# A change to a kernel

A Trainium2 kernel in raw Bass. Each change is traced through the code before it is run; then its result is given, and at the end why.

## The inputs

From the reference program:

~~~python
D_MODEL = 1024
BATCH = 1
SEQ = 256
DEPTH = 2
HEAD_DIM = 64
BRANCH_WIDTH = D_MODEL
N_BRANCH = 3
SSM_INNER = BRANCH_WIDTH
SSM_HEAD_DIM = 64
SSM_HEADS = SSM_INNER // SSM_HEAD_DIM
SSM_GROUPS = 4
SSM_HEADS_PER_GROUP = SSM_HEADS // SSM_GROUPS
SSM_STATE = 128
SSM_CONV_DIM = SSM_INNER + 2 * SSM_GROUPS * SSM_STATE
CONV_WIDTH = 4
SSD_CHUNK = 128
SWA_HEADS = BRANCH_WIDTH // HEAD_DIM
SWA_KV_HEADS = 4
SWA_GROUP = SWA_HEADS // SWA_KV_HEADS
SWA_WINDOW = 128
SWA_BLOCK = 128
FOX_HEADS = BRANCH_WIDTH // HEAD_DIM
FOX_BLOCK = 128
ROPE_THETA = 10000.0
NORM_EPS = 1e-6
IN_SIZES = (SSM_CONV_DIM, SSM_INNER, SSM_HEADS,
            SWA_HEADS * HEAD_DIM, SWA_KV_HEADS * HEAD_DIM, SWA_KV_HEADS * HEAD_DIM, BRANCH_WIDTH,
            FOX_HEADS * HEAD_DIM, FOX_HEADS * HEAD_DIM, FOX_HEADS * HEAD_DIM, FOX_HEADS, BRANCH_WIDTH,
            N_BRANCH * D_MODEL)
N_IN = sum(IN_SIZES)
DEPTH_2 = 1
MEM_LEN = 256
SSM_WIDTH = 512
SSM_GROUP = 16
SSM_STATE_2 = 64
def setup_inputs(seed=0):
    out = dict(first_inputs(seed))
    for name, value in second_inputs(seed + 1).items():
        if name != "x":
            out[name + "_2"] = value
    return out
def setup_inputs(seed=0):
    import zlib
    import numpy as np
    out = dict(_drawn_inputs(seed))
    spreads = {}
    factors = {'sinks': 3.731,
     'g_mem_2': 8.0,
     'lam_re_2': 64.0,
     'log_dt_2': 173.504,
     'c_im_2': 28.816,
     'g_q_2': 26.126,
     'g_k_2': 35.378,
     'g_qm_2': 6.594,
     'g_km_2': 7.961,
     'b_group_2': 52.976,
     'b_expert_2': 36.951,
     'lam_im_2': 8.0,
     'b_re_2': 8.0,
     'b_im_2': 8.0,
     'c_re_2': 8.0,
     'w_glu_2': 4.385,
     'g_ffn_2': 6.909}
    for name, (base, spread) in spreads.items():
        noise = np.random.default_rng([zlib.crc32(name.encode()), seed]).standard_normal(out[name].shape)
        drawn = base * np.exp(spread * noise) if base else spread * noise
        out[name] = __import__('jax').numpy.asarray(drawn.astype(out[name].dtype))
    for name, factor in factors.items():
        out[name] = (out[name] * factor).astype(out[name].dtype)
    return out
~~~

## The kernel

This version passes the check below. Parts that the changes do not touch are left out, as marked.

~~~python
from contextlib import ExitStack
from dataclasses import dataclass
import numpy as np
import concourse.bass as bass
from concourse import mybir
F32 = mybir.dt.float32
F32R = mybir.dt.float32r
BF16 = mybir.dt.bfloat16
I32 = mybir.dt.int32
ALU = mybir.AluOpType
ACT = mybir.ActivationFunctionType
AX = mybir.AxisListType.X
ADD, SUB, MUL, MAX, MIN = ALU.add, ALU.subtract, ALU.mult, ALU.max, ALU.min
P = 128
D = 1024
S = 256
T = S // P
KD = D // P
# ... lines 19 to 23 left out
LAYERS = 2
AHEAD = 3
PK = 2
CH = 512
# ... lines 28 to 33 stand in the diff
KVH = 4
# ... lines 35 to 41 left out
EXP, FF = 32, 512
NGRP, EPG = 4, 8
MORE = 3
# ... lines 45 to 48 left out
RING, LOOK = 8, 6
# ... lines 50 to 57 left out
UNITS = [(t, h) for t in range(T) for q in range(0, HEADS, 4) for h in (q, q + 1)]
# ... lines 59 to 69 left out
    for _ in main:
        pass
def run(steps):
    for _ in steps:
        pass
def idle(n):
    for _ in range(n):
# ... lines 77 to 82 left out
    def __call__(self, sem, by=1):
# ... lines 84 to 87 left out
        self.engine, self.sem, self.n = engine, sem, {}
        self.last = None
    def did(self, inst, sem=None, value=None):
        sem = self.sem if sem is None else sem
        if value is None:
            value = self.n.get(sem.name, 0) + 1
        self.n[sem.name] = value
        inst.then_inc(sem, 1)
        self.last = (sem, value)
    def prev(self):
        sem, value = self.last
        self.engine.wait_ge(sem, value)
class Banks:
    def __init__(self, slots):
        self.slots, self.at = slots, 0
# ... lines 103 to 117 left out
class Chunk:
    name: tuple
    lhs: tuple
    src: object
    n_k: int
    n: int
    out: str
    dst: object = None
    scale: object = None
    bias: object = None
    first: bool = False
# ... lines 129 to 134 stand in the diff
        starts = {}
        def sb(name, cols, dt=F32):
            starts[name] = -(-nc.sbuf_base // 32) * 32
            return ctx.enter_context(nc.sbuf_tensor(name, [P, cols], dt))
        def over_tile(name, cols, tile, skip=0, dt=F32R):
            return nc.alloc_sbuf_tensor_at(name, [P, cols], dt, offset=starts[tile] + 4 * skip)
        def sem(name):
            return ctx.enter_context(nc.semaphore(name))
        own_act, own_dve, own_pool = sem("act"), sem("dve"), sem("pool")
        in_consts, in_x, in_rows, in_mem, in_pos = (sem("in_" + n) for n in ("consts", "x", "rows", "mem", "pos"))
# ... lines 145 to 163 stand in the diff
        m_hi, m_lo, m_used = sem("m_hi_made"), sem("m_lo_made"), sem("m_used")
# ... lines 165 to 171 stand in the diff
        y_hi, y_lo = sb("y_hi", KD * S, F32R), sb("y_lo", KD * S, F32R)
        merged = sb("merged", T * D)
        R = [sb(f"r{i}", T * D) for i in range(11)]
# ... lines 175 to 181 stand in the diff
        maskbf = sb("masks_bf16", 3 * P, BF16)
# ... lines 183 to 186 left out
        ident, upto, ones_gt = consts[:, 0:128], consts[:, 128:256], consts[:, 256:512]
        ones, above = consts[:, 256:384], consts[:, 384:512]
        causal01 = consts[:, 128:256]
        causal_mask, window_mask = maskbf[:, 0:P], maskbf[:, P:3 * P]
        def tok(ap):
            return ap.rearrange("p (t c) -> p t c", t=T)
# ... lines 193 to 196 left out
        hT = tuple(by_k(a[:, :], KD) for a in (h_hi, h_lo))
        yT = tuple(by_k(a[:, :], KD) for a in (y_hi, y_lo))
        h_all, y_all = (by_k(over_tile(n + "_all", KD * S, n + "_hi", 0, F32)[:, :], KD) for n in ("h", "y"))
        at = [0]
# ... lines 201 to 211 stand in the diff
        es_b = stat(T * HEADS)
# ... lines 213 to 227 left out
        COLS1, COLS2 = d["cols_at"][0:2], d["cols_at"][2]
        ROWS1, ROWS2 = d["rows_at"][0:2], d["rows_at"][2]
        scaled_splits = [0]
        def split(tag, src, pair, n_k, ready=None, heads=None, col0=None, whole=False):
            scaled_splits[0] += col0 is not None and not whole
            return Split(tag, src, pair, n_k, ready, heads, col0, scaled_splits[0], whole)
        def cols_of(tag, w, c0, n, dst3, dcol, kind="plain", scale=None, lhs=hT, whole=False):
            got = []
            for o in range(0, n, CH):
                m = min(CH, n - o)
                got.append(Chunk((tag, o // CH), lhs, w[:, c0 + o:c0 + o + m], KD, m, kind,
                                 dst=lambda t, o=o, m=m: dst3[:, t, dcol + o:dcol + o + m], scale=scale, whole=whole))
            return got
        def mix_of(tag, y3, n_k, wg, wp, bias, first, lhs=None, **ready):
# ... lines 242 to 257 left out
        xbc = [tok(R[0][:, :]), tok(R[1][:, :])]
        za, kvb, qb, zb = tok(R[2][:, :]), tok(R[7][:, 0:D]), tok(R[6][:, :]), tok(R[8][:, :])
        cq, ck, cv, zc = (tok(R[i][:, :]) for i in range(4))
        y_a, y_b, y_c = (tok(R[i][:, :]) for i in (5, 8, 3))
# ... lines 262 to 272 left out
        q_rot = tok(R[9][:, :])
# ... lines 274 to 291 stand in the diff
                              gb[:, g0 + i * D:g0 + (i + 1) * D], i == 0, **ready)
# ... lines 293 to 310 left out
        def mix2(i, tag, y, wup, first=False, **ready):
            return mix_of((tag, 2), y, 4, w2[:, GATES2 + i * D:GATES2 + (i + 1) * D], d[wup], None, first, **ready)
        e2["memory"] = mix2(1, "dsa", y_dsa, "w_up_dsa", True, heads="dsa")
        e2["ssm"] = mix2(2, "mem", y_m, "w_up_mem", heads="mem")
# ... lines 315 to 333 stand in the diff
            return 8 if x == 0 else UNITS_OF if x < BLOCKS else 4
        def unit_halves(u):
            tiles = w_halves + [(y_hi, y_lo), (y_hi, y_lo), (h_hi, h_lo), (h_hi, h_lo)]
            hi, lo = tiles[u % RING]
# ... lines 338 to 345 left out
        ht = [tok(over_tile(f"ht_{n}", T * D, f"r{2 + i}")[:, :]) for i, n in enumerate(("hi", "lo"))]
        xt = [tuple(by_k(over_tile(f"xt_{n}{i}", KD * 2 * P, f"r{4 + 2 * i + j}")[:, :], KD) for j, n in enumerate(("hi", "lo"))) for i in range(2)]
# ... lines 348 to 356 left out
        both = bias_rows[0][:, 0:144].rearrange("p (q e) -> p q e", q=2 * T)
# ... lines 358 to 363 left out
        row_i = bias_rows[1][:, 4:4 + 2 * PAIRS].bitcast(I32)
# ... lines 365 to 375 stand in the diff
        @block.tensor
        def tensor_program(e):
            nx = Awaited()
            bulk, work, mixed, ssm_banks = Banks([0, 1, 2, 3]), Banks([4, 5, 6]), Banks([7]), Banks([4, 5, 6, 7])
            n_piece, n_used, n_bias = [0], [0], [0]
            def take(ring, key):
                b = ring.turn()
                uses[b] += 1
                if uses[b] > 1:
                    e.wait_ge(drained[b], uses[b] - 1)
                acc[key] = (b, uses[b])
                return b, banks[b]
            def await_drained(key):
                b, n = acc[key]
                e.wait_ge(drained[b], n)
# ... lines 391 to 409 left out
            def product(out_, stat_pair, mov_pair, first, last, shared=False):
                (sh, sl), (mh, ml) = stat_pair, mov_pair
                e.matmul(out_, sh, mh, start=first, stop=False, skip_group_check=shared)
                e.matmul(out_, sh, ml, start=False, stop=False, skip_group_check=shared)
                return e.matmul(out_, sl, mh, start=False, stop=last, skip_group_check=shared)
            def next_piece():
                n = n_piece[0]
                n_piece[0] += 1
                e.wait_ge(w_lo, n + 1)
                return (n,) + halves(n)
# ... lines 420 to 428 left out
            def dense(chunks):
                for c in chunks:
                    if c.split is not None:
# ... lines 432 to 446 stand in the diff
                            for k in range(PK):
# ... lines 448 to 460 left out
            def attention(tag, units, heads, dv, hs, keys_of, scores, v_of, p_buf, pT_buf):
                per_bank = min(CH // dv, heads)
                filled = {}
                for i in range(len(units) + 2):
# ... lines 465 to 480 left out
                    if i >= 2:
# ... lines 482 to 485 left out
                        for j in range(2):
# ... lines 487 to 498 left out
                            if filled[g] == per_bank:
                                done.then_inc(full[b], 1)
                    yield
            def mamba(l):
# ... lines 503 to 508 stand in the diff
                transposes(("b_tok", l), [bcT[:, g, 0:P] for g in range(GROUPS)])
                yield
                yield
                e.wait_ge(adt_ready, l + 1)
# ... lines 513 to 553 left out
            def window(l):
# ... lines 555 to 561 left out
                def scores(h, t, dst):
                    keys, par = (t + 1) * P, HD * (h % 2)
# ... lines 564 to 568 left out
                yield
# ... lines 570 to 593 stand in the diff
            def prepare():
                yield
                e.wait_ge(normed_made, nx(normed_made, T))
# ... lines 597 to 793 left out
        def vector_program(v):
# ... lines 795 to 797 left out
            def await_full(key):
                b, n = acc[key]
                v.wait_ge(full[b], n)
                return b, n, banks[b]
            def await_drained(key):
                b, n = acc[key]
                v.wait_ge(drained[b], n)
            def tt(out_, a, b, op, sem=None, value=None):
                o.did(v.tensor_tensor(out_, a, b, op), sem, value)
            def ts(out_, a, s1, s2, op0, op1=None, sem=None, value=None):
                o.did(v.tensor_scalar(out_, a, s1, s2, op0) if op1 is None else v.tensor_scalar(out_, a, s1, s2, op0, op1), sem, value)
            def stt(out_, a, s1, b, op0, op1, sem=None, value=None):
                o.did(v.scalar_tensor_tensor(out_, a, s1, b, op0, op1), sem, value)
# ... lines 811 to 833 left out
            def do_split(s):
# ... lines 835 to 847 left out
                for g in range(len(groups) + 1):
                    if g < len(groups):
                        k = groups[g][2]
                        b, n, bank = await_full(("split", s.tag, g))
                        if g >= 2:
                            v.wait_ge(split_made, 4 * s.order - 5 + g)
                        tt(by_k(scratch[2 + g % 2][:, 0:w * P], w), by_k(bank[:, 0:w * P], w), bc(small_cols[:, s.col0 + k:s.col0 + k + w], P), MUL, drained[b], n)
                    if g:
                        hi, lo = groups[g - 1][1]
# ... lines 857 to 863 stand in the diff
                        v.wait_ge(tanh_made, nx(tanh_made))
# ... lines 865 to 883 left out
            n_piece, n_fed = [0], [0]
# ... lines 885 to 890 left out
            def dense(chunks):
# ... lines 892 to 901 stand in the diff
                stt(r, x, -1.0, x, MUL, MAX, abs_made)
                v.wait_ge(exp_abs, nx(exp_abs))
# ... lines 904 to 920 left out
            def mamba(l):
                col = COLS1[l]
                for half in range(2):
# ... lines 924 to 939 left out
                    v.wait_ge(tanh_made, nx(tanh_made))
                    ts(R[3 + half][:, :], R[3 + half][:, :], 0.5, 0.5, MUL, ADD)
                    o.prev()
                    tt(R[half][:, :], R[half][:, :], R[3 + half][:, :], MUL, conv_ready)
# ... lines 944 to 950 stand in the diff
                stt(dt, dtr, 0.0, dt, MAX, ADD)
                o.prev()
                v.wait_ge(a_made, l + 1)
# ... lines 954 to 1020 left out
            def attention(tag, units, heads, dv, hs, keys_of, before, y3, stats_of, sink=None, gated=False):
                mx_all, sum_all = stats_of
                per_bank = min(CH // dv, heads)
                filled = {}
                for i in range(len(units) + 2):
                    if i < len(units):
                        t, h0 = units[i]
                        before(i, t, h0)
                        b, n, bank = await_full(("sc", tag, i))
                        c = t * heads + h0
                        mx = mx_all[:, c:c + hs + 1:hs]
                        o.did(v.tensor_reduce(mx, bank[:, 0:2 * keys_of(t)].rearrange("p (h k) -> p h k", h=2), AX, MAX))
                        o.prev()
                        if sink is not None:
                            tt(mx, mx, sink[:, h0:h0 + hs + 1:hs], MAX)
                            o.prev()
                        ts(mx, mx, -1.0, None, MUL, sem=max_made)
                    if i >= 2:
                        t, h0 = units[i - 2]
                        for j in range(2):
                            g = (t, (h0 + j * hs) // per_bank)
                            filled[g] = filled.get(g, 0) + 1
                            if filled[g] == per_bank:
                                first = g[1] * per_bank
                                finish(tag, g, t, first, i - 2, heads, dv, per_bank, y3, mx_all, sum_all, sink, gated)
                    yield
# ... lines 1047 to 1070 left out
            def window(l):
                await_drained(((("kv", l), 0), 1))
                for t in range(T):
# ... lines 1074 to 1076 left out
                    rope(k_dup[:, t, :, 0, :], kvb[:, t, 0:256].rearrange("p (g c) -> p g c", g=KVH), cosT[:, t, :], sinT[:, t, :],
# ... lines 1078 to 1107 stand in the diff
                o.prev()
# ... lines 1109 to 1461 left out
            def moe():
# ... lines 1463 to 1506 left out
                for t in range(T):
# ... lines 1508 to 1510 left out
                    o.prev()
# ... lines 1512 to 1522 stand in the diff
                weave(dense(L[l]["forget"]), forget(l), n_pieces(L[l]["forget"]), FORGET)
# ... lines 1524 to 1546 left out
        def scalar_program(a):
# ... lines 1548 to 1552 left out
            def await_full(key):
                b, n = acc[key]
                a.wait_ge(full[b], n)
                return b, banks[b]
            def await_drained(key):
                b, n = acc[key]
                a.wait_ge(drained[b], n)
# ... lines 1560 to 1580 left out
            def do_split(s):
# ... lines 1582 to 1587 left out
                for g, (hi, lo), k in groups_of(s):
                    if s.col0 is None:
                        b, bank = await_full(("split", s.tag, g))
                        a.copy(hi, by_k(bank[:, 0:w * P], w)).then_inc(half_made, 1)
                    else:
# ... lines 1593 to 1598 stand in the diff
                        if c.scale is None:
                            a.copy(c.dst(t), bank[:, 0:c.n]).then_inc(drained[b], 1)
                        else:
                            a.mul(c.dst(t), bank[:, 0:c.n], c.scale).then_inc(drained[b], 1)
# ... lines 1603 to 1626 left out
            def dense(chunks):
# ... lines 1628 to 1637 stand in the diff
                b, bank = await_full(key)
                a.copy(dst, bank).then_inc(drained[b], 1)
            def copy_blocks(key, yT_, n_k):
                w = min(4, n_k)
                for g in range(T * n_k // w):
                    t, k = divmod(g * w, n_k)
                    b, bank = await_full(key + (g,))
                    a.copy(yT_[:, k:k + w, t * P:(t + 1) * P], by_k(bank[:, 0:w * P], w)).then_inc(drained[b], 1)
            def exp_of_abs(r):
                a.wait_ge(abs_made, nx(abs_made))
                a.activation(r, r, ACT.Exp, scale=-1.0).then_inc(exp_abs, 1)
# ... lines 1649 to 1654 stand in the diff
                    yield
                for g in range(4):
                    t, k = divmod(4 * g, KD)
                    b, bank = await_full(("x_tok", l, g))
                    a.copy(x_tok[:, t, k * P:(k + 4) * P], bank[:, :]).then_inc(drained[b], 1)
# ... lines 1660 to 1685 left out
            def attention(tag, units, heads, dv, hs, keys_of, p_buf, pT_buf, stats_of, sink=False):
                mx_all, sum_all = stats_of
                per_bank = min(CH // dv, heads)
                filled = {}
                for i in range(len(units) + 2):
                    if i < len(units):
                        t, h0 = units[i]
                        keys, c = keys_of(t), t * heads + h0
                        a.wait_ge(max_made, nx(max_made))
                        b, bank = await_full(("sc", tag, i))
                        for j in range(2):
                            done = a.activation(p_buf[i % 2][:, j * keys:(j + 1) * keys], bank[:, j * keys:(j + 1) * keys], ACT.Exp,
                                                bias=mx_all[:, c + j * hs:c + j * hs + 1], accum_out=sum_all[:, c + j * hs:c + j * hs + 1])
                        done.then_inc(drained[b], 1)
                    if 1 <= i <= len(units):
                        n = 2 * keys_of(units[i - 1][0])
                        b, bank = await_full(("pt", tag, i - 1))
                        a.copy(pT_buf[(i - 1) % 2][:, 0:n], bank[:, 0:n]).then_inc(drained[b], 1)
                    if i >= 2 and sink:
                        t, h0 = units[i - 2]
                        for j in range(2):
                            g = (t, (h0 + j * hs) // per_bank)
                            filled[g] = filled.get(g, 0) + 1
                            if filled[g] == per_bank:
                                c = t * heads + g[1] * per_bank
                                a.wait_ge(sink_sum, nx(sink_sum))
                                a.activation(es_b[:, c:c + per_bank], es_b[:, c:c + per_bank], ACT.Exp).then_inc(sink_exp, 1)
                    yield
            p_4, pT_4 = [R[4][:, 0:CH], R[4][:, CH:2 * CH]], [R[4][:, 2 * CH:3 * CH], R[4][:, 3 * CH:4 * CH]]
            p_9, pT_9 = [R[9][:, 0:CH], R[9][:, CH:2 * CH]], [R[9][:, 2 * CH:3 * CH], R[9][:, 3 * CH:4 * CH]]
            def window(l):
# ... lines 1717 to 1722 left out
                yield from attention(("b", l), UNITS, HEADS, HD, 2, lambda t: (t + 1) * P, p_4, pT_4, att["b"], sink=True)
# ... lines 1724 to 1729 stand in the diff
                yield from attention(("c", l), UNITS, HEADS, HD, 2, lambda t: (t + 1) * P, p_4, pT_4, att["c"])
                yield
            def sin_cos(sn, cs, x, tmp):
                a.wait_ge(angle_made, nx(angle_made))
# ... lines 1734 to 1841 left out
            a.wait_ge(in_consts, 32)
            a.wait_ge(in_x, 32)
            for l in range(LAYERS):
                if l:
# ... lines 1846 to 1851 stand in the diff
                weave(dense(L[l]["forget"]), forget(l), n_pieces(L[l]["forget"]), FORGET)
# ... lines 1853 to 1870 left out
            moe()
# ... lines 1872 to 1877 stand in the diff
                tmc = R[8][:, D:2 * D].rearrange("p (a i c) -> p a i c", a=2, i=4)
# ... lines 1879 to 1908 left out
            def moe():
                for t in range(T):
                    g.wait_ge(ht_hi_made, t + 1)
                    g.tensor_tensor(by_k(ht[1][:, t, :], KD), apart(normed3[:, t, :], KD), by_k(ht[0][:, t, :].bitcast(F32), KD), SUB).then_inc(ht_lo_made, 1)
# ... lines 1913 to 1923 stand in the diff
                    n_fed[0] += 1
                    if n >= 6 + n_halved:
# ... lines 1926 to 1941 stand in the diff
            def load_rows(l):
# ... lines 1943 to 1945 left out
                r0 = ROWS1[l]
# ... lines 1947 to 1961 left out
            def ssm():
# ... lines 1963 to 1967 left out
                for k in range(4):
# ... lines 1969 to 1974 left out
                    if k == 1:
                        s.wait_ge(states_ready, 2)
# ... lines 1977 to 1988 stand in the diff
                else:
                    weave(dense(L[l]["last"]), prepare(), n_pieces(L[l]["last"]), PREPARE)
            r0 = ROWS2["small"]
# ... lines 1992 to 2032 left out
                s.dma_start(out[t * P:(t + 1) * P, :], x3[:, t, :]).then_inc(stored, 16)
# ... lines 2034 to 2040 stand in the diff
# ... lines 2041 to 2051 left out
    c[:, 1056:1064] = np.arange(8, 0, -1)
# ... lines 2053 to 2058 stand in the diff
    from concourse.bass_utils import run_bass_kernel_spmd as run
# ... lines 2060 to 2062 left out
    cols, at = [], []
# ... lines 2064 to 2075 left out
    rows, rat = [], []
    def addr(v):
        r0 = sum(len(x) for x in rows)
# ... lines 2079 to 2098 left out
    arrays = {"x": a["x"][0], "w_in": a["w_in"], "w_proj": a["w_proj"], "w_out": a["w_out"],
              "consts": shape_constants(), "cols": np.concatenate(cols, 1), "rows": np.concatenate(rows)[None, :],
# ... lines 2101 to 2106 stand in the diff
        arrays[n] = a[n + "_2"][0]
    feed, d = {}, {}
    for n, v in arrays.items():
        v = np.ascontiguousarray(v)
# ... lines 2111 to 2116 stand in the diff
    r = run(nc, [feed], core_ids=[0])
    return r.results[0]["out_x"].reshape(1, S, D)
~~~

## The check

Each version is built for the chip and then run in the instruction-level simulator with its race detector on. The run must end, and the outputs must be finite and agree with the reference within bounds. A version can fail by a data race, a semaphore race, a deadlock, NaN or inf, wrong values, a read of memory that it has not written, or a refusal by the build. The simulator fills memory that was never written with NaN and refuses most reads of bytes that still belong to an earlier tile.

## Change 1, to the kernel above

~~~diff
--- before.py
+++ after.py
@@ -28,6 +28,7 @@
 EPS = 1e-6
 NEG = -1e30
 XBC, ZA, DT, KV, ZB = 0, 2048, 3072, 4112, 4624
+NARROW = 32
 QB, CQ, CK, CV, CF, CZ, GATES = 3088, 5648, 6672, 7696, 8720, 8736, 9760
 N_IN = GATES + 3 * D
 HEADS, HD = 16, 64
@@ -129,6 +130,7 @@
     split: object = None
     needs: object = None
     whole: bool = False
+    pk: int = PK
 def build(nc, d, out):
     ctx = ExitStack()
     with ctx:
@@ -145,19 +147,20 @@
         in_rows2, in_final, in_glu, in_router, stored = (sem(n) for n in ("in_rows2", "in_final", "in_glu", "in_router", "stored"))
         in_raw = [sem(f"in_raw{i}") for i in range(6)]
         in_bias = [sem(f"in_bias{i}") for i in range(2)]
+        in_gates, gates_stored = sem("in_gate_bias"), sem("gate_bias_stored")
         in_quarter = [sem(f"in_quarter{i}") for i in range(2)]
         w_hi, w_lo, w_used, bias_used = sem("w_hi_made"), sem("w_lo_made"), sem("w_used"), sem("bias_used")
         full = [sem(f"full{i}") for i in range(8)]
         drained = [sem(f"drained{i}") for i in range(8)]
-        squares_summed, rs_guess, tanh_made, half_made, exp_abs, a_made, sink_exp, ya_squared, exp_soft, trig_made, dt5_made, rad_made, gelu_tanh, glu_tanh, gate_silu = (
-            sem(n) for n in ("squares_summed", "rs_guess", "tanh_made", "half_made", "exp_abs", "a_made", "sink_exp", "ya_squared", "exp_soft",
+        squares_summed, rs_guess, tanh_made, half_made, gates_hi, cum_made, exp_abs, a_made, sink_exp, ya_squared, exp_soft, trig_made, dt5_made, rad_made, gelu_tanh, glu_tanh, gate_silu = (
+            sem(n) for n in ("squares_summed", "rs_guess", "tanh_made", "half_made", "gates_hi_made", "cum_made", "exp_abs", "a_made", "sink_exp", "ya_squared", "exp_soft",
                              "trig_made", "dt5_made", "rad_made", "gelu_tanh", "glu_tanh", "gate_silu"))
         var_made, abs_made, max_made, sink_sum, conv_made, ya_made, soft_in, angle_made, rad_in, gelu_in, scaled_made = (
             sem(n) for n in ("var_made", "abs_made", "max_made", "sink_sum", "conv_made", "ya_made", "soft_in", "angle_made", "rad_in", "gelu_in", "scaled_made"))
-        masks_made, normed_made, split_made, conv_ready, adt_ready, xds_ready, lhs_ready, m_ready = (
-            sem(n) for n in ("masks_made", "normed_made", "split_made", "conv_ready", "adt_ready", "xds_ready", "lhs_ready", "m_ready"))
-        y_a_ready, rope_ready, bias_mat, merged_ready, rot_ready, sel_ready, y_dsa_done, heads_ready, v_ready, states_ready, gelu_ready, y_ssm_done = (
-            sem(n) for n in ("y_a_ready", "rope_ready", "bias_mat", "merged_ready", "rot_ready", "sel_ready", "y_dsa_done", "heads_ready",
+        masks_made, gates_lo, normed_made, split_made, conv_ready, adt_ready, xds_ready, lhs_ready, m_ready = (
+            sem(n) for n in ("masks_made", "gates_lo_made", "normed_made", "split_made", "conv_ready", "adt_ready", "xds_ready", "lhs_ready", "m_ready"))
+        y_a_ready, rope_ready, lf_ready, merged_ready, rot_ready, sel_ready, y_dsa_done, heads_ready, v_ready, states_ready, gelu_ready, y_ssm_done = (
+            sem(n) for n in ("y_a_ready", "rope_ready", "lf_ready", "merged_ready", "rot_ready", "sel_ready", "y_dsa_done", "heads_ready",
                              "v_ready", "states_ready", "gelu_ready", "y_ssm_done"))
         quarter_scaled, quarter_used, x_final = sem("quarter_scaled"), sem("quarter_used"), sem("x_final")
         in_moe = [sem(f"in_moe{i}") for i in range(6)]
@@ -165,7 +168,7 @@
         in_gain, ht_hi_made, ht_lo_made, mask_ready, slots_ready = (sem(n) for n in ("in_gain", "ht_hi_made", "ht_lo_made", "mask_ready", "slots_ready"))
         more_ready, hid_hi_made = (sem(n) for n in ("more_ready", "hid_hi_made"))
         scattered, in_y = ([sem(f"{n}{i}") for i in range(2)] for n in ("scattered", "in_y"))
-        consts = sb("consts", 1408)
+        consts = sb("consts", 1280)
         small_cols = sb("small_cols", d["cols"].shape[1])
         x_t = sb("x", T * D)
         h_hi, h_lo = sb("h_hi", KD * S, F32R), sb("h_lo", KD * S, F32R)
@@ -175,7 +178,8 @@
         w_raw = sb("w_raw", 6 * PK * CH)
         w_halves = [(sb(f"w_hi{i}", PK * CH, F32R), sb(f"w_lo{i}", PK * CH, F32R)) for i in range(4)]
         bias_rows = [sb(f"bias{i}", CH) for i in range(2)]
-        small = sb("small", 1792)
+        small = sb("small", 1856)
+        picks = sb("picks", 17, F32R)
         rows = sb("rows", 80)
         scratch = [sb(f"scratch{i}", CH) for i in range(4)]
         idbf = sb("ident_bf16", P, BF16)
@@ -201,11 +205,15 @@
         def stat(n):
             a = small[:, at[0]:at[0] + n]
             at[0] += n
-            if at[0] > 1792:
+            if at[0] > 1856:
                 raise ValueError("statistics area is full")
             return a
         nrm = (stat(2 * T), stat(T), stat(T), stat(T))
-        dtr, fr_, dt, adt, z_a, q_a, lf, z_f, q_f = (tok(stat(32)) for _ in range(9))
+        dt, adt, z_a, q_a, z_f, q_f = (tok(stat(32)) for _ in range(6))
+        lf2 = tok(stat(T * 64))
+        lf = lf2[:, :, 0:16]
+        narrow = tok(stat(T * NARROW))
+        dtr, fr_ = narrow[:, :, 0:16], narrow[:, :, 16:32]
         na, decs = stat(16), stat(32)
         ss8, r8, tmp8 = stat(8), stat(8), stat(8)
         att = {n: (stat(T * h), stat(T * h)) for n, h in (("b", HEADS), ("c", HEADS), ("dsa", 8), ("mem", 4))}
@@ -274,18 +282,23 @@
         k_dup = R[7][:, D:2 * D].rearrange("p (t g u c) -> p t g u c", t=T, g=KVH, u=2)
         k_flat = tok(R[7][:, D:2 * D])
         qT, kT_b, kT_c = by_k(R[6][:, :], KD), by_k(R[10][:, 0:D], KVH), by_k(R[7][:, :], KD)
-        lf_mats = [R[10][:, 3 * i * P:3 * (i + 1) * P] for i in range(4)]
+        cum = over_tile("cum", S, "r10", D)[0:64, :]
         mem3, memT = tok(R[7][:, :]), by_k(R[5][:, :], KD)
+        G = 3 * D // P
+        gates_raw = merged[:, 0:LAYERS * G]
+        gates_half = [over_tile(f"gates_{n}", LAYERS * G, "merged", (i + 1) * P)[:, :] for i, n in enumerate(("hi", "lo"))]
+        bias_halves = [over_tile(f"bias_halves{i}", CH, f"bias{i}")[0:2, :] for i in range(2)]
         L = []
         for l in range(LAYERS):
-            w, wp, gb, g0, c = d["w_in"][l], d["w_proj"][l], d["rows"], ROWS1[l] + 80, COLS1[l]
+            w, wp, gb, g0, c = d["w_in"][l], d["w_proj"][l], d["gate_rows"], l * 3 * D, COLS1[l]
             e = {}
             e["h"] = split(("h", l), normed, hT, KD, col0=c["norm"])
-            e["first"] = cols_of(("dt", l), w, DT, 16, dtr, 0) + cols_of(("xbc0", l), w, XBC, D, xbc[0], 0)
+            thin = Chunk(("narrow", l), hT, d["w_narrow"][l], KD, NARROW, "turned", dst=scratch[0][0:NARROW, 0:S], pk=KD)
+            e["first"] = [thin] + cols_of(("xbc0", l), w, XBC, D, xbc[0], 0)
             e["mamba"] = (cols_of(("xbc1", l), w, XBC + D, D, xbc[1], 0) + cols_of(("za", l), w, ZA, D, za, 0, "silu")
                           + cols_of(("qb", l), w, QB, D, qb, 0, scale=HD ** -0.5) + cols_of(("kv", l), w, KV, CH, kvb, 0)
                           + cols_of(("zb", l), w, ZB, D, zb, 0, "silu"))
-            e["window"] = (cols_of(("cf", l), w, CF, 16, fr_, 0) + cols_of(("cq", l), w, CQ, D, cq, 0, scale=HD ** -0.5)
+            e["window"] = (cols_of(("cq", l), w, CQ, D, cq, 0, scale=HD ** -0.5)
                            + cols_of(("ck", l), w, CK, D, ck, 0) + cols_of(("cv", l), w, CV, D, cv, 0) + cols_of(("zc", l), w, CZ, D, zc, 0, "silu"))
             def mix(i, tag, y, **ready):
                 return mix_of((tag, l), y, KD, w[:, GATES + i * D:GATES + (i + 1) * D], wp[i],
@@ -315,19 +328,22 @@
         e2["last"] = mix2(0, "ssm", None, "w_up_ssm", lhs=(ysT,)) + out_of("out2", d["w_out_2"], (merged_ready, 8 * LAYERS + 8), whole=True)
         e2["ffn"] = split("ffn", normed3, (h_all,), KD, whole=True)
         pieces = []
-        def add_pieces(src, n_k, n):
-            for k0 in range(0, n_k, PK):
-                pieces.append((src[k0 * P:(k0 + PK) * P, :], n))
+        def add_pieces(c):
+            if c.pk == KD:
+                pieces.append((c.src.rearrange("p (k n) -> p k n", k=KD), c.n, KD))
+                return
+            for k0 in range(0, c.n_k, PK):
+                pieces.append((c.src[k0 * P:(k0 + PK) * P, :].rearrange("(k p) n -> p k n", p=P), c.n, PK))
         def n_pieces(chunks):
-            return sum(c.n_k // PK for c in chunks)
+            return sum(c.n_k // c.pk for c in chunks)
         for l in range(LAYERS):
             for stage in ("first", "mamba", "window", "forget", "last"):
                 for c in L[l][stage]:
-                    add_pieces(c.src, c.n_k, c.n)
+                    add_pieces(c)
         n_halved = len(pieces)
         for stage in ("kmv", "q", "sparse", "memory", "ssm", "last"):
             for c in e2[stage]:
-                add_pieces(c.src, c.n_k, c.n)
+                add_pieces(c)
         def first_unit(x):
             return 0 if x == 0 else UNITS_OF * x - 4
         def units_in(x):
@@ -365,11 +381,12 @@
         unit_row, token_row, index_row = consts[:, 1088:1216], consts[:, 1216:1218], consts[:, 1218:1250]
         def halves(n):
             hi, lo = w_halves[n % 4]
-            cols = pieces[n][1]
-            return tuple(a[:, 0:PK * cols].rearrange("p (k n) -> p k n", k=PK) for a in (hi, lo))
+            _, cols, k = pieces[n]
+            return tuple(a[:, 0:k * cols].rearrange("p (k n) -> p k n", k=k) for a in (hi, lo))
         def raw_of(n):
             c = (n % 6) * PK * CH
-            return w_raw[:, c:c + PK * pieces[n][1]].rearrange("p (k n) -> p k n", k=PK)
+            _, cols, k = pieces[n]
+            return w_raw[:, c:c + k * cols].rearrange("p (k n) -> p k n", k=k)
         acc, used_at, last_pv = {}, {}, {}
         uses = [0] * 8
         block = ctx.enter_context(nc.Block())
@@ -432,15 +449,24 @@
                         do_split(c.split)
                     if c.needs is not None:
                         await_split(c.needs)
+                    if c.out == "turned":
+                        b, bank = take(bulk, (c.name, 0))
+                        n, hi, lo = next_piece()
+                        for k in range(KD):
+                            done = product(bank[0:c.n, 0:S], (hi[:, k, :], lo[:, k, :]), tuple(a[:, k, :] for a in c.lhs), k == 0, k == KD - 1)
+                        done.then_inc(full[b], 1)
+                        used_at[n] = (full[b], acc[(c.name, 0)][1])
+                        yield
+                        continue
                     got = [take(bulk, (c.name, t)) for t in range(T)]
                     if c.bias is not None:
                         slot = n_bias[0] % 2
                         n_bias[0] += 1
                         e.wait_ge(in_bias[slot], 16 * ((n_bias[0] + 1) // 2))
                         for b, bank in got:
-                            done = e.matmul(bank[:, 0:c.n], ones[0:1, :], bias_rows[slot][0:1, 0:c.n], start=True, stop=False)
+                            done = e.matmul(bank[:, 0:c.n], picks[0:2, 16:17].to_broadcast([2, P]), bias_halves[slot][:, 0:c.n], start=True, stop=False)
                         done.then_inc(bias_used, 1)
-                    for k0 in range(0, c.n_k, PK):
+                    for k0 in range(0, c.n_k, c.pk):
                         n, hi, lo = (whole_piece if c.whole else next_piece)()
                         ends = k0 + PK == c.n_k
                         for t, (b, bank) in enumerate(got):
@@ -503,6 +529,12 @@
                 for half in range(2):
                     await_drained((((f"xbc{half}", l), 1), 1))
                     transposes(("raw", l, half), blocks_of(xbc[half], KD))
+                    if half == 0:
+                        await_drained((("narrow", l), 0))
+                        b, bank = take(work, ("thin", l))
+                        for t in range(T):
+                            done = e.transpose(bank[:, t * NARROW:(t + 1) * NARROW], scratch[0][0:NARROW, t * P:(t + 1) * P], ident[0:NARROW, 0:NARROW])
+                        done.then_inc(full[b], 1)
                     yield from idle(5)
                 e.wait_ge(conv_ready, 2 * l + 2)
                 transposes(("x_tok", l), [xT[:, k, t * P:(t + 1) * P] for t in range(T) for k in range(KD)])
@@ -570,24 +602,22 @@
             def forget(l):
                 await_drained(((("cq", l), 1), 1))
                 transposes(("qTc", l), blocks_of(cq, KD))
+                e.wait_ge(lf_ready, l + 1)
+                b, bank = take(work, ("cum", l))
+                e.matmul(bank[0:64, 0:P], lf2[:, 0, :], upto, start=True, stop=True)
+                e.matmul(bank[0:64, P:S], lf2[:, 0, :], ones, start=True, stop=False)
+                e.matmul(bank[0:64, P:S], lf2[:, 1, :], upto, start=False, stop=True).then_inc(full[b], 1)
                 yield
                 await_drained(((("ck", l), 1), 1))
                 transposes(("kTc", l), blocks_of(ck, KD))
                 yield
                 await_drained(("kTc", l, 3))
+                await_drained(("cum", l))
                 def scores(h, t, dst):
                     keys, par = (t + 1) * P, HD * (h % 2)
                     e.matmul(dst, qT[par:par + HD, h // 2, t * P:(t + 1) * P], kT_c[par:par + HD, h // 2, 0:keys], start=True, stop=False)
-                    bm = lf_mats[mats[0] % 4]
-                    mats[0] += 1
-                    e.wait_ge(bias_mat, nx(bias_mat))
-                    if t == 0:
-                        e.matmul(dst, upto, bm[:, 0:P], start=False, stop=False)
-                        return e.matmul(dst, idbf[:, :], causal_mask, start=False, stop=True)
-                    e.matmul(dst, upto, bm[:, P:3 * P], start=False, stop=False)
-                    e.matmul(dst[:, 0:P], ones, bm[:, 0:P], start=False, stop=False)
-                    return e.matmul(dst[:, P:2 * P], idbf[:, :], causal_mask, start=False, stop=True)
-                mats = [0]
+                    e.matmul(dst, picks[0:64, h:h + 1].to_broadcast([64, P]), cum[:, 0:keys], start=False, stop=False)
+                    return e.matmul(dst[:, t * P:(t + 1) * P], idbf[:, :], causal_mask, start=False, stop=True)
                 yield from attention(("c", l), UNITS, HEADS, HD, 2, lambda t: (t + 1) * P, scores, lambda h, b: cv[:, b, h * HD:(h + 1) * HD],
                                      [R[4][:, 0:CH], R[4][:, CH:2 * CH]], [R[4][:, 2 * CH:3 * CH], R[4][:, 3 * CH:4 * CH]])
                 yield
@@ -857,7 +887,7 @@
                         v.wait_ge(half_made, nx(half_made))
                         tt(lo, by_k(scratch[2 + (g - 1) % 2][:, 0:w * P], w), hi.bitcast(F32), SUB, split_made)
             def evict(c):
-                for t in range(T):
+                for t in range(T if c.out != "turned" else 0):
                     if c.out == "silu":
                         e_t = scratch[n_silu[0] % 2]
                         n_silu[0] += 1
@@ -892,10 +922,10 @@
                 for c in chunks:
                     if c.split is not None:
                         do_split(c.split)
-                    for k0 in range(0, c.n_k, PK):
+                    for k0 in range(0, c.n_k, c.pk):
                         feed(n_piece[0] + AHEAD)
                         n_piece[0] += 1
-                        if k0 + PK == c.n_k:
+                        if k0 + c.pk == c.n_k:
                             evict(c)
                         yield
             def log1p_exp_neg_abs(r, x, z, q):
@@ -944,7 +974,7 @@
                     yield
                 yield
                 v.wait_ge(in_rows, 16 * (l + 1))
-                await_drained(((("dt", l), 0), 1))
+                await_drained(("thin", l))
                 tt(dtr, dtr, dt_bias.unsqueeze(1).to_broadcast([P, T, 16]), ADD)
                 o.prev()
                 log1p_exp_neg_abs(dt, dtr, z_a, q_a)
@@ -1078,30 +1108,25 @@
                          KVH, R[10][:, 0:256].rearrange("p (h c) -> p h c", h=KVH))
                     o.did(v.tensor_copy(k_dup[:, t, :, 1, :], k_dup[:, t, :, 0, :]), rope_ready)
                     yield
-                await_drained(((("cf", l), 0), 1))
                 tt(fr_, fr_, f_bias.unsqueeze(1).to_broadcast([P, T, 16]), ADD)
                 o.prev()
                 log1p_exp_neg_abs(lf, fr_, z_f, q_f)
                 stt(lf, fr_, 0.0, lf, MIN, SUB)
+                o.prev()
+                o.did(v.tensor_copy(lf2[:, :, 32:48], lf), lf_ready)
                 yield
                 yield
                 await_drained(((("zb", l), 1), 1))
                 yield from attention(("b", l), UNITS, HEADS, HD, 2, lambda t: (t + 1) * P, lambda i, t, h0: None, y_b, att["b"], sink=sinks, gated=True)
                 yield
             def forget(l):
-                yield
-                yield
-                def mats(i, t, h0):
-                    for j in range(2):
-                        h = h0 + 2 * j
-                        bm = lf_mats[(2 * i + j) % 4]
-                        if t == 0:
-                            ts(bm[:, 0:P], above, lf[:, 0, h:h + 1], None, MUL, sem=bias_mat)
-                        else:
-                            ts(bm[:, 0:P], above, lf[:, 0, h:h + 1], None, MUL)
-                            ts(bm[:, P:3 * P], ones_gt, lf[:, 1, h:h + 1], None, MUL, sem=bias_mat)
+                v.wait_ge(cum_made, l + 1)
+                b, n, bank = await_full(("cum", l))
+                stt(cum[32:64, :], bank[32:64, 0:S], -1.0, cum[32:64, :].bitcast(F32), MUL, SUB, drained[b], n)
+                yield
+                yield
                 await_drained(((("zc", l), 1), 1))
-                yield from attention(("c", l), UNITS, HEADS, HD, 2, lambda t: (t + 1) * P, mats, y_c, att["c"], gated=True)
+                yield from attention(("c", l), UNITS, HEADS, HD, 2, lambda t: (t + 1) * P, lambda i, t, h0: None, y_c, att["c"], gated=True)
                 yield
             def sin_cos(x, n, tmp):
                 ts(n, x, TURNS, ROUND, MUL, ADD)
@@ -1512,11 +1537,16 @@
                     stt(x3[:, t, :], yt[:, 1, :], top2[:, t:t + 1], x3[:, t, :], MUL, ADD, x_final)
             v.wait_ge(in_consts, 32)
             o.did(v.tensor_copy(maskbf[:, 0:3 * P], consts[:, 512:896]))
+            o.did(v.tensor_copy(picks[:, :], consts[:, 1250:1267]))
+            o.did(v.memset(lf2, 0.0))
             o.did(v.tensor_copy(idbf[:, :], ident), masks_made)
             v.wait_ge(in_x, 32)
             for l in range(LAYERS):
                 normalize(x3, normed)
                 do_split(L[l]["h"])
+                if l == 0:
+                    v.wait_ge(gates_hi, 1)
+                    tt(gates_half[1], gates_raw, gates_half[0].bitcast(F32), SUB, gates_lo)
                 run(dense(L[l]["first"]))
                 weave(dense(L[l]["mamba"]), mamba(l), n_pieces(L[l]["mamba"]), MAMBA)
                 weave(dense(L[l]["window"]), window(l), n_pieces(L[l]["window"]), WINDOW)
@@ -1593,6 +1623,12 @@
                         await_drained(("split", s.tag, g))
                         a.copy(hi, by_k(scratch[2 + g % 2][:, 0:w * P], w)).then_inc(half_made, 1)
             def evict(c):
+                if c.out == "turned":
+                    for key in silus[-2:]:
+                        await_drained(key)
+                    b, bank = await_full((c.name, 0))
+                    a.copy(c.dst, bank[0:c.n, 0:S]).then_inc(drained[b], 1)
+                    return
                 for t in range(T):
                     if c.out == "plain":
                         b, bank = await_full((c.name, t))
@@ -1628,10 +1664,10 @@
                 for c in chunks:
                     if c.split is not None:
                         do_split(c.split)
-                    for k0 in range(0, c.n_k, PK):
+                    for k0 in range(0, c.n_k, c.pk):
                         feed(n_piece[0] + AHEAD)
                         n_piece[0] += 1
-                        if k0 + PK == c.n_k:
+                        if k0 + c.pk == c.n_k:
                             evict(c)
                         yield
             def copy_out(key, dst):
@@ -1649,6 +1685,9 @@
             def mamba(l):
                 for half in range(2):
                     copy_blocks(("raw", l, half), raw_c[half], KD)
+                    if half == 0:
+                        b, bank = await_full(("thin", l))
+                        a.copy(narrow, tok(bank[:, 0:T * NARROW])).then_inc(drained[b], 1)
                     yield from idle(4)
                     a.wait_ge(conv_made, nx(conv_made))
                     a.activation(R[3 + half][:, :], R[half][:, :], ACT.Tanh, scale=0.5).then_inc(tanh_made, 1)
@@ -1724,6 +1763,8 @@
                 yield
             def forget(l):
                 copy_blocks(("qTc", l), qT, KD)
+                b, bank = await_full(("cum", l))
+                a.mul(cum, bank[0:64, 0:S], -1.0).then_inc(cum_made, 1)
                 yield
                 copy_blocks(("kTc", l), kT_c, KD)
                 yield
@@ -1846,6 +1887,9 @@
                     await_drained(((("out", l - 1), 1), 1))
                 rms_factor(x3, normed)
                 do_split(L[l]["h"])
+                if l == 0:
+                    a.wait_ge(in_gates, 16 * LAYERS)
+                    a.copy(gates_half[0], gates_raw).then_inc(gates_hi, 1)
                 run(dense(L[l]["first"]))
                 weave(dense(L[l]["mamba"]), mamba(l), n_pieces(L[l]["mamba"]), MAMBA)
                 weave(dense(L[l]["window"]), window(l), n_pieces(L[l]["window"]), WINDOW)
@@ -1872,6 +1916,20 @@
         @block.gpsimd
         def pool_program(g):
             o = Own(g, own_pool)
+            def gate_biases():
+                g.wait_ge(gates_lo, 1)
+                for i in range(2):
+                    for m in range(LAYERS):
+                        g.dma_start(d["gate_rows"][i:i + 1, m * 3 * D:(m + 1) * 3 * D].rearrange("a (p g) -> p (a g)", p=P), gates_half[i][:, m * G:(m + 1) * G]).then_inc(gates_stored, 16)
+                g.wait_ge(gates_stored, 32 * LAYERS)
+                n = 0
+                for l in range(LAYERS):
+                    for c in L[l]["forget"] + L[l]["last"]:
+                        if c.bias is not None:
+                            if n >= 2:
+                                g.wait_ge(bias_used, n - 1)
+                            g.dma_start(bias_halves[n % 2][:, 0:c.n], c.bias).then_inc(in_bias[n % 2], 16)
+                            n += 1
             def scale_quarter(k):
                 at_ = (R[9], R[7])[k % 2]
                 c0, c1 = (at_[:, j * CH:(j + 1) * CH].rearrange("p (i c) -> p i c", i=4) for j in (2, 3))
@@ -1913,11 +1971,12 @@
                 for x in range(BLOCKS - 1):
                     store_rows(x)
                 store_rows(BLOCKS - 1)
+            gate_biases()
             run(ssm())
             moe()
         @block.sync
         def sync_program(s):
-            n_piece, n_fed, n_bias = [0], [0], [0]
+            n_piece, n_fed = [0], [0]
             def feed(upto):
                 while n_fed[0] <= min(upto, len(pieces) - 1):
                     n = n_fed[0]
@@ -1926,16 +1985,10 @@
                         s.wait_ge(*used_at[n - 6])
                     elif n >= 6:
                         s.wait_ge(w_lo, n - 5)
-                    s.dma_start(raw_of(n), pieces[n][0].rearrange("(k p) n -> p k n", p=P)).then_inc(in_raw[n % 6], 16)
+                    s.dma_start(raw_of(n), pieces[n][0]).then_inc(in_raw[n % 6], 16)
             def dense(chunks):
                 for c in chunks:
-                    if c.bias is not None:
-                        slot = n_bias[0] % 2
-                        if n_bias[0] >= 2:
-                            s.wait_ge(bias_used, n_bias[0] - 1)
-                        n_bias[0] += 1
-                        s.dma_start(bias_rows[slot][0:1, 0:c.n], c.bias).then_inc(in_bias[slot], 16)
-                    for k0 in range(0, c.n_k, PK):
+                    for k0 in range(0, c.n_k, c.pk):
                         feed(n_piece[0] + AHEAD + 2)
                         n_piece[0] += 1
                         yield
@@ -1977,12 +2030,15 @@
                         s.dma_start(R[0][:, :].rearrange("p (k n) -> p k n", k=4), d["w_glu"].rearrange("(k p) n -> p k n", p=P)).then_inc(in_glu, 16)
                 yield
                 yield
-            s.dma_start(consts[:, 0:1408], d["consts"]).then_inc(in_consts, 16)
+            s.dma_start(consts[:, 0:1280], d["consts"]).then_inc(in_consts, 16)
             s.dma_start(small_cols[:, :], d["cols"]).then_inc(in_consts, 16)
             for t in range(T):
                 s.dma_start(x_t[:, t * D:(t + 1) * D], d["x"][t * P:(t + 1) * P, :]).then_inc(in_x, 16)
             for l in range(LAYERS):
                 load_rows(l)
+                if l == 0:
+                    for m in range(LAYERS):
+                        s.dma_start(gates_raw[:, m * G:(m + 1) * G], d["rows"][:, ROWS1[m] + 80:ROWS1[m] + 80 + 3 * D].rearrange("a (p g) -> p (a g)", p=P)).then_inc(in_gates, 16)
                 run(dense(L[l]["first"] + L[l]["mamba"] + L[l]["window"] + L[l]["forget"]))
                 if l < LAYERS - 1:
                     run(dense(L[l]["last"]))
@@ -2034,7 +2090,7 @@
             s.wait_ge(stored, 16 * T)
 def shape_constants():
     i = np.arange(P)
-    c = np.zeros((P, 1408), np.float32)
+    c = np.zeros((P, 1280), np.float32)
     c[:, 0:128] = np.eye(P)
     c[:, 128:256] = i[:, None] <= i[None, :]
     c[:, 256:384] = 1.0
@@ -2053,6 +2109,8 @@
     c[:, 1088:1216] = np.arange(1, P + 1)
     c[:, 1216:1218] = 2 * (i[:, None] + P * np.arange(T)) + 1
     c[:, 1218:1250] = np.arange(EXP)
+    c[0:64, 1250:1266] = i[0:64, None] % 32 == np.arange(16)
+    c[:, 1266] = 1.0
     return c
 def kernel(**inputs):
     import concourse.bacc as bacc
@@ -2101,6 +2159,8 @@
               "b_re": b_pad["re"], "b_im": b_pad["im"], "c_re": c_pad["re"], "c_im": c_pad["im"],
               "mem": a["mem_2"][0], "pos": a["positions_2"],
               "pos_col": a["positions_2"].reshape(T, P).T}
+    thin = np.concatenate([a["w_in"][:, :, c:c + 16] for c in (DT, CF)], 2)
+    arrays["w_narrow"] = thin.reshape(LAYERS, KD, P, NARROW).transpose(0, 2, 1, 3).reshape(LAYERS, P, KD * NARROW)
     for n in ("w_in", "w_out"):
         arrays[n + "_2"] = a[n + "_2"][0]
     for n in ("w_mem_kv", "w_glu", "w_up_ssm", "w_up_dsa", "w_up_mem", "w_group", "w_expert", "w_gate", "w_up", "w_down"):
@@ -2111,6 +2171,7 @@
         feed["in_" + n] = v
         d[n] = nc.dram_tensor("in_" + n, v.shape, mybir.dt.from_np(v.dtype), kind="ExternalInput").ap()
     d["cols_at"], d["rows_at"] = at, rat
+    d["gate_rows"] = nc.dram_tensor("gate_rows", (2, LAYERS * 3 * D), F32R, kind="Internal").ap()
     d["y_rows"] = nc.dram_tensor("y_rows", (2 * S, D), F32, kind="Internal").ap()
     out = nc.dram_tensor("out_x", (S, D), F32, kind="ExternalOutput").ap()
     build(nc, d, out)
~~~

### Trace

1. The diff, in order.
 - `NARROW`, `pk`: a chunk field and a 32-column width.
 - Semaphores: `in_gates`, `gates_stored`, `gates_hi`, `gates_lo`, `cum_made` and `lf_ready` are new; `bias_mat` goes.
 - `consts` 1408 to 1280, `small` 1792 to 1856, `picks` with 17 F32R columns.
 - Stats: `lf2` [P,2,64] and `narrow` [P,2,32], with `dtr`, `fr_` and `lf` as slices.
 - `lf_mats` becomes `cum`, 64 rows at R[10] columns 1024..1279. Gate tiles lie over `merged`, `bias_halves` over `bias0/1`.
 - The `dt` and `cf` chunks become one "turned" chunk; pieces become triples.
 - PE: the turned product, bias K=2, thin transposes, the `cum` matmuls, new forget scores.
 - DVE and ACT: eviction, `cum` halves, gate halves, `lf` copy.
 - Pool: gate store and bias loads. Sync: bias loads leave, gate loads come.
 - Host: constants, `w_narrow`, `gate_rows`.

2. Thin piece. Does it fit the ring? `raw_of` needs 8*32 = 256 columns of 1024. The host gives [l, p, k, n], and `"p (k n) -> p k n"` with k=8 reads it back. `n_pieces` counts 8//8 = 1. DVE, ACT and sync loop `range(0, c.n_k, c.pk)`, one trip, and PE calls `next_piece()` once. The product is 32 rows by 256 tokens over k = 0..7, with start at 0 and stop at 7. `used_at[n] = (full[b], ...)` names the final product's increment. The feeding code that reads it is left out.

3. Thin eviction. ACT writes `scratch[0][0:32, 0:256]` after draining `silus[-2:]`. PE waits for `(("narrow", l), 0)`, the key `take` stored. Two transposes put [128,32] at columns 0..31 and 32..63, and ACT copies both to `narrow`. Could a later silu overwrite `scratch[0]` first? ACT passes `await_full(("thin", l))` in mamba's first step, while `za` follows eight `xbc1` pieces. The weave plan is not printed, so only this order of the two lists is visible. DVE reads `dtr` after `await_drained(("thin", l))`, and `fr_` later in its own order.

4. Gate halves. Sync loads two [128,24] blocks (24*128 = 3072); ACT waits for 32, the full count. ACT writes columns 128..175, DVE 256..303, and raw is 0..47, so they are disjoint. Pool waits for `gates_lo`, which follows `gates_hi`. Four stores give 64 = `32 * LAYERS` before any DRAM read. The Trainium skill says a float32r destination always casts and that casts need SWDGE; these DMAs are on GpSimd. Is `merged` written before the stores read it? A biased chunk on PE waits for `in_bias`, which follows `gates_stored`. The order of chunks in `mix_of`, its bias slicing, and the home of `normed` are left out.

5. Bias ring. Load n=2 waits `bias_used >= 1`, n=3 waits 2, and the last waits N-2. PE waits 16, 16, 32, 32. Each slot has one load in flight. `picks[0:2,16:17]` is 1.0 in both rows (`c[:, 1266] = 1.0`), so the matmul sums hi and lo. Pool reaches `ssm()` after the last load; nothing printed in the layers waits on Pool other than for these loads.

6. `cum` values. `lf2` is cleared, then columns 0..15 and 32..47 hold `lf`. The matmuls give the inclusive sum for tokens 0..127, then `ones` times tile 0 plus `upto` times tile 1. The second `start=True` clears bits in the bank, but the first region is complete and keeps its data. ACT writes -c to 64 rows. DVE makes rows 32..63 equal to -c minus the rounded value, with PSUM, input and output all starting at partition 32. `picks` row i selects h when i % 32 == h, so hi plus lo is added. The old bias was c_q - c_k; the dropped c_q is constant in a softmax row, and the maximum comes from the same scores. Values close.

7. `cum` order. PE waits `lf_ready >= l+1`, raised once per layer. ACT raises `cum_made` without draining, then DVE waits for it and drains the bank. PE waits `await_drained(("cum", l))` before scores. Is there a cycle on ring 4, 5, 6? `kTc` block 2 takes the `cum` bank again and needs DVE's drain, which needs ACT's first forget step, which needs only `qTc` and the `cum` matmuls, issued earlier. No cycle appears there.

8. Space and legality. `consts` loses 128 columns, `small` gains 64 and `picks` 17 (24 when padded): a net shrink. Stats grow by 384 - 288 = 96 against 64 of new limit; the old total is left out, so it cannot be formed. The constant columns reach 1267, under 1280. `picks` and `cum` are F32R on both sides of their matmul.

9. The new scores matmul, row by row of the array. For h=1: `par = 64`, so `qT[64:128, 0, ...]` against `kT_c[64:128, ...]` is a K=64 matmul on array rows 64..127 into `dst`. Next comes `e.matmul(dst, picks[0:64, h:h+1]..., cum[:, 0:keys], ...)`, K=64 on rows 0..63, same `dst`, no wait between. Does queue order suffice? The Trainium skill's PSUM page says different row tiles cannot access one bank at the same time, that software must synchronize them, and that two such TensorE writes of one tiling mode into one bank and quadrant raise a collision or give wrong sums. Its TensorE page shows matmuls on distinct row groups starting about 4 ns apart.

10. Did the removed code have this pair? It followed the q·k matmul with `upto`, K=128, which shares rows 64..127 and so cannot be a disjoint row tile. `window` adds its mask with a left-out matmul. For even h both new K=64 matmuls use rows 0..63, so there is no pair. For odd h, units 1, 3, ... of both t have it; h=3 as the second head of unit 1 repeats it. `idbf`, K=128, comes only after `picks`. `UNITS` pairs h with h+2, so the two q·k matmuls in a bank have one parity; `picks` breaks that separation for odd heads. No line closes this.

11. Weighing. Thin piece, gate store, `cum` algebra and semaphore counts close on printed lines, apart from the left-out parts noted above. The open place is step 9: a row-64 tile and a row-0 tile write one bank and quadrant unsynchronized, met in the first odd unit of forget in layer 0. Whether the simulator treats the two as overlapping is uncertain, since both sit on one queue. If it does, the failure is a PSUM bank conflict; if it does not, the version likely passes. The forecast is a narrow lean to the conflict.

Verdict before the run: it fails with a data race (chance of passing: 48 in 100).

### Result

The version failed with a data race.

~~~text
PsumBankConflict: PSUM bank conflict (core 0): PE WRITE(bank5) and the earlier PE WRITE(bank5) both use PSUM bank 5, partitions 0-31, and nothing orders them: the earlier instruction is PE instruction #1392 and engine PE is only synchronized with PE instructions through #1349. PSUM collision: two Tensor Engine matmuls from different row tiles (stationary operands at SBUF partitions 64 and 0, tiling mode 64x128) write the same PSUM bank quadrant (partitions 0-127 and 0-127) without ordering. The PE array runs different row tiles of one tiling mode concurrently; on trn2 this is NRT error 1004 (PSUM_COLLISION) at 4 or more fp32 columns per matmul and silently wrong sums at 1-2 columns.
Prior Instruction I-1745 :  PE Matmult wait:S[drained5]>=30 out=[dt.float32@bank5_set:[[512, 128], [1, 128]]] in=[dt.float32@r7_set+131072:[[2048, 64], [1, 128]], dt.float32@r6_set+131072:[[2048, 64], [1, 128]]] start_tensor_calc=True stop_tensor_calc=False tile_size=(64, 128) tile_position=(64, 0) 
Current Instruction I-1746 :  PE Matmult out=[dt.float32@bank5_set:[[512, 128], [1, 128]]] in=[dt.float32r@cum_51_set:[[256, 64], [1, 128]], dt.float32r@picks_set+1:[[17, 64], [0, 128]]] start_tensor_calc=False stop_tensor_calc=False tile_size=(64, 128) tile_position=(0, 0) 
~~~

## Trying a fix

Step 9 found this fault: I-1745 is its q·k matmul at tile position (64, 0), I-1746 the `picks`/`cum` one at (0, 0), both in bank 5, quadrants 0-127. Odd heads need `picks` and `cum` on rows 64..127; an interposed mask would leave the next head's pair exposed.

~~~diff
--- before.py
+++ after.py
@@ -283,5 +283,5 @@
         k_flat = tok(R[7][:, D:2 * D])
         qT, kT_b, kT_c = by_k(R[6][:, :], KD), by_k(R[10][:, 0:D], KVH), by_k(R[7][:, :], KD)
-        cum = over_tile("cum", S, "r10", D)[0:64, :]
+        cum = over_tile("cum", S, "r10", D)[:, :]
         mem3, memT = tok(R[7][:, :]), by_k(R[5][:, :], KD)
         G = 3 * D // P
@@ -605,7 +605,9 @@
                 e.wait_ge(lf_ready, l + 1)
                 b, bank = take(work, ("cum", l))
-                e.matmul(bank[0:64, 0:P], lf2[:, 0, :], upto, start=True, stop=True)
-                e.matmul(bank[0:64, P:S], lf2[:, 0, :], ones, start=True, stop=False)
-                e.matmul(bank[0:64, P:S], lf2[:, 1, :], upto, start=False, stop=True).then_inc(full[b], 1)
+                for r in (0, 64):
+                    e.matmul(bank[r:r + 64, 0:P], lf2[:, 0, :], upto, start=True, stop=True)
+                    e.matmul(bank[r:r + 64, P:S], lf2[:, 0, :], ones, start=True, stop=False)
+                    done = e.matmul(bank[r:r + 64, P:S], lf2[:, 1, :], upto, start=False, stop=True)
+                done.then_inc(full[b], 1)
                 yield
                 await_drained(((("ck", l), 1), 1))
@@ -617,5 +619,5 @@
                     keys, par = (t + 1) * P, HD * (h % 2)
                     e.matmul(dst, qT[par:par + HD, h // 2, t * P:(t + 1) * P], kT_c[par:par + HD, h // 2, 0:keys], start=True, stop=False)
-                    e.matmul(dst, picks[0:64, h:h + 1].to_broadcast([64, P]), cum[:, 0:keys], start=False, stop=False)
+                    e.matmul(dst, picks[par:par + 64, h:h + 1].to_broadcast([64, P]), cum[par:par + 64, 0:keys], start=False, stop=False)
                     return e.matmul(dst[:, t * P:(t + 1) * P], idbf[:, :], causal_mask, start=False, stop=True)
                 yield from attention(("c", l), UNITS, HEADS, HD, 2, lambda t: (t + 1) * P, scores, lambda h, b: cv[:, b, h * HD:(h + 1) * HD],
@@ -1123,5 +1125,6 @@
                 v.wait_ge(cum_made, l + 1)
                 b, n, bank = await_full(("cum", l))
-                stt(cum[32:64, :], bank[32:64, 0:S], -1.0, cum[32:64, :].bitcast(F32), MUL, SUB, drained[b], n)
+                stt(cum[32:64, :], bank[32:64, 0:S], -1.0, cum[32:64, :].bitcast(F32), MUL, SUB)
+                stt(cum[96:128, :], bank[96:128, 0:S], -1.0, cum[96:128, :].bitcast(F32), MUL, SUB, drained[b], n)
                 yield
                 yield
@@ -1765,5 +1768,5 @@
                 copy_blocks(("qTc", l), qT, KD)
                 b, bank = await_full(("cum", l))
-                a.mul(cum, bank[0:64, 0:S], -1.0).then_inc(cum_made, 1)
+                a.mul(cum, bank[:, 0:S], -1.0).then_inc(cum_made, 1)
                 yield
                 copy_blocks(("kTc", l), kT_c, KD)
@@ -2110,5 +2113,5 @@
     c[:, 1216:1218] = 2 * (i[:, None] + P * np.arange(T)) + 1
     c[:, 1218:1250] = np.arange(EXP)
-    c[0:64, 1250:1266] = i[0:64, None] % 32 == np.arange(16)
+    c[:, 1250:1266] = i[:, None] % 32 == np.arange(16)
     c[:, 1266] = 1.0
     return c
~~~

Each head's q·k and bias matmuls now start at the same partition, `par`, so no bank gets two row tiles. The second copy of `cum` fills rows 64..127 and adds no column to any tile; `full` and `drained` still rise once. New risks are the column tile at output partition 64, the upper rows of R[10], and faults that the first run never reached, such as the later bias ring. Chance of passing: 77 in 100.

The patched version passed the check.

The run confirms that the conflict is gone in the simulator; the patched version was not run on a chip. The patch cures the fault and keeps the whole change; it costs three more matmuls and one more `stt` per layer. No other printed place needs mending. "no bank gets two row tiles" is false: units of both parities reuse the score banks, separated by the `drained` waits in `take`. "Odd heads need" is too strong: K=128 with zeroed rows would also do.

## Why change 1 failed

Before the change, `upto` with K=128 followed the q·k matmul and shared its rows. A chip would be harmed: the page measured error 1004 at 4 or more columns, and this matmul has 128.

The trace in hindsight. The forecast was right, by a narrow lean. Step 9 decided it and holds; step 10 holds too, on why the old scores and the even heads were clear. Recounted: stats 6·32 + 128 + 64 = 384 against 9·32 = 288, stores 4·16 = 64, and ring 4, 5, 6 returns to the `cum` bank at `kTc` block 2.

The message settles step 11's doubt whether row tiles on one queue count as overlapping: they do. The pass of the patched version, with the remaining code unchanged, settles for the simulator the left-out parts on which steps 2, 3, 4 and 8 rested: feeding, the weave plan, aliasing of `merged`, bias slicing and the stats total. The trace named no second fault, and the runs showed none.

To carry over. When a K<128 matmul writes a PSUM bank, compare the start partition of its operands with that of the neighbouring matmuls into the same bank and quadrant, for every value of the index that sets it (here the parity of the head). Disjoint row tiles of one tiling mode writing one bank and quadrant need an order that the PE queue does not give.
